# A change to a kernel

A Trainium2 kernel in Tile for eight cores. Each change is traced through the code before it is run; then its result is given, and at the end why.

## The inputs

From the reference program:

~~~python
D_MODEL = 1024
BATCH = 1
SEQ = 1024
DEPTH = 2
MEM_LEN = 256
N_EVEN = (DEPTH + 1) // 2
N_ODD = DEPTH // 2
EPS = 1e-6
A_HEADS = 4
A_WIDTH = D_MODEL // 2
HEAD_DIM = A_WIDTH // A_HEADS
IDX_HEADS = 16
IDX_DIM = 64
TOPK_MAX = 256
Q_BLOCK = 128
ROPE_THETA = 500000.0
POOL_WINDOWS = (2, 4, 8, 16)
B_WIDTH = D_MODEL - A_WIDTH
POOL_GROUP = B_WIDTH // len(POOL_WINDOWS)
AB_SIZES = (A_WIDTH, A_WIDTH, A_WIDTH, B_WIDTH, IDX_HEADS * IDX_DIM, IDX_HEADS, IDX_DIM)
IN_AB = sum(AB_SIZES)
AB_SPLITS = [int(s) for s in np.cumsum(AB_SIZES)[:-1]]
D_CONV = D_MODEL
CONV_WIDTH = 31
C_HEADS = 4
C_HEAD_DIM = D_MODEL // C_HEADS
D_FF = -(-8 * D_MODEL // (3 * 256)) * 256
kernel_name = 'hybrid_dsa_pool_conformer_trunk'
~~~

The reference program's inputs, by name, type and shape, before any split over the cores:

~~~text
x: bfloat16 [1, 1024, 1024]
mem: bfloat16 [1, 256, 1024]
norm_mix: bfloat16 [2, 1024]
norm_cross: bfloat16 [2, 1024]
norm_mem: bfloat16 [2, 1024]
norm_ffn: bfloat16 [2, 1024]
w_in_ab: bfloat16 [1, 1024, 3152]
a_q_norm: bfloat16 [1, 128]
a_k_norm: bfloat16 [1, 128]
pool_w: bfloat16 [1, 4, 128, 128]
pool_scale: bfloat16 [1, 512]
w_out_ab: bfloat16 [1, 1024, 1024]
conv_w_in: bfloat16 [1, 1024, 2048]
conv_b_in: bfloat16 [1, 2048]
conv_dw_w: bfloat16 [1, 31, 1024]
conv_dw_b: bfloat16 [1, 1024]
conv_ln_g: bfloat16 [1, 1024]
conv_ln_b: bfloat16 [1, 1024]
conv_w_out: bfloat16 [1, 1024, 1024]
cross_wq: bfloat16 [2, 1024, 1024]
cross_wk: bfloat16 [2, 1024, 1024]
cross_wv: bfloat16 [2, 1024, 1024]
cross_q_norm: bfloat16 [2, 256]
cross_k_norm: bfloat16 [2, 256]
cross_wo: bfloat16 [2, 1024, 1024]
ffn_w_gate: bfloat16 [2, 1024, 2816]
ffn_w_up: bfloat16 [2, 1024, 2816]
ffn_w_down: bfloat16 [2, 2816, 1024]
~~~

## The kernel

This version passes the check below. Parts that the changes do not touch are left out, as marked.

~~~python
import numpy as np
import concourse.bass as bass
from concourse import mybir
F32 = mybir.dt.float32
BF = mybir.dt.bfloat16
H16 = mybir.dt.float16
AF = mybir.ActivationFunctionType
OP = mybir.AluOpType
AX = mybir.AxisListType
PSUM = bass.MemoryType.PSUM
NEG = -1.0e30
EPS = 1e-6
ROUNDS = 12
D0 = 0.5006
def input_shard_spec():
    c8 = ("core_b", "hbm")
    a8 = ("core_a", "core_b", "hbm")
    return {
        "x": (None, a8, None),
        "cross_wk": ("core_a", None, c8),
        "cross_wv": ("core_a", None, c8),
        "norm_mem": ("core_a", None),
# ... lines 23 to 33 left out
    def cs(half):
        rot = 2 * half
        inv = (np.float32(500000.0) ** (-np.arange(half, dtype=np.float32) * np.float32(2.0) / np.float32(rot))).astype(np.float32)
        ang = (t[:, None] * inv[None, :]).astype(np.float32)
        return np.cos(ang.astype(np.float64)).astype(np.float32), np.sin(ang.astype(np.float64)).astype(np.float32)
# ... lines 39 to 52 left out
def kernel(tc, ins, outs):
# ... lines 54 to 60 left out
    with es:
        P = lambda name, bufs=1, **k: es.enter_context(tc.tile_pool(name=name, bufs=bufs, **k))
# ... lines 63 to 71 left out
        def big(shape, dtype=F32):
            return ps.tile(shape, dtype, name="big", tag="big")
        def one(shape, dtype=F32):
            return ps1.tile(shape, dtype, name="one", tag="one")
        def xst(dtype=F32):
            return wk2.tile([128, 512], dtype, name="xs", tag="xs", bufs=3)
        def small(n, name):
            return sm.tile([128, n], F32, name=name, tag=name)
        x_bf = con.tile([128, 1024], BF, name="x_bf")
        for hf in range(2):
            nc.sync.dma_start(out=x_bf[:, hf * 512:(hf + 1) * 512], in_=ins["x"][0, :, hf * 512:(hf + 1) * 512])
        ident = con.tile([128, 128], F32, name="ident")
        nc.scalar.dma_start(out=ident[:], in_=id_d[:, :])
        def gain(name, l, eng=None):
            t = gp.tile([128, 1024], BF, name="gain", tag="gain")
            (eng or nc.gpsimd).dma_start(out=t[:], in_=ins[name][l, :].partition_broadcast(128))
            return t
        g_mix0 = gain("norm_mix", 0, nc.scalar)
        W = ins["w_in_ab"][0, :, :].rearrange("(k p) n -> p k n", p=128)
        wik = con.tile([128, 8, 80], BF, name="wik")
        nc.sync.dma_start(out=wik[:], in_=W[:, :, 3072:3152])
        pidg = nc.gpsimd.partition_id()
        pids = nc.sync.partition_id()
        pidv = nc.vector.partition_id()
        tab = con.tile([128, 128], F32, name="tab")
        nc.gpsimd.dma_start(out=tab[:], in_=tab_d[bass.ds(pidg * 128, 128), :])
        def rowb(name, ap, n, dtype=BF, eng=None):
            t = con.tile([128, n], dtype, name=name)
            (eng or nc.gpsimd).dma_start(out=t[:], in_=ap.partition_broadcast(128))
            return t
        gk = rowb("gk", ins["a_k_norm"][0, :], 128)
        gq = rowb("gq", ins["a_q_norm"][0, :], 128)
        id_h = con.tile([128, 128], H16, name="id_h")
        id_b = con.tile([128, 128], BF, name="id_b")
        ones_c = con.tile([128, 1], BF, name="ones_c")
        nc.vector.memset(ones_c[:], 1.0)
        mhalf = con.tile([128, 16], F32, name="mhalf")
        nc.vector.memset(mhalf[:], -0.5)
        colrows = con.tile([128, 128], BF, name="colrows")
        h = con.tile([128, 1024], F32, name="h")
        ik_s = per.tile([128, 256], BF, name="ik_s")
        ik_a = per.tile([128, 8, 256], BF, name="ik_a")
        k_s = per.tile([128, 1024], BF, name="k_s")
        k_a = per.tile([128, 8, 1024], BF, name="k_a")
        v_s = per.tile([128, 512], H16, name="v_s")
        v_a = per.tile([128, 8, 512], H16, name="v_a")
        uh_s = per.tile([128, 64], H16, name="uh_s")
        uh_a = per.tile([128, 8, 64], H16, name="uh_a")
        xgB = per.tile([128, 8, 512], H16, name="xgB")
        yr = per.tile([128, 8, 128], H16, name="yr")
        mk_s = per.tile([128, 1024], BF, name="mk_s")
        mk_a = per.tile([128, 8, 1024], BF, name="mk_a")
        mv_s = per.tile([128, 512], H16, name="mv_s")
        mv_a = per.tile([128, 8, 512], H16, name="mv_a")
        GR = [list(range(8))]
        blk = {}
        def block(n, tiles):
            if "es" in blk:
                blk["es"].close()
            blk["es"] = es.enter_context(ExitStack())
            blk["cc"] = blk["es"].enter_context(tc.collective(replica_groups=GR, shared_outs=[t[:] for t in tiles], sems=n))
            blk["i"] = 0
        def sem():
            blk["i"] += 1
            return blk["cc"], blk["cc"].sems[blk["i"] - 1]
        block(6, (ik_a, k_a, v_a, uh_a, mk_a, mv_a))
        def gather(dst, src):
            cc, s = sem()
            inc = cc.remote_dma_broadcast_einops(dst, src, remote_sem=s, repeat="R p f -> S p R f")
            cc.wait_inc(s, inc, acquire=[dst])
        def a2a(dst, src):
            cc, s = sem()
            inc = cc.remote_dma_broadcast_einops(dst, src, remote_sem=s, rearrange="R P S F -> S P R F")
            cc.wait_inc(s, inc, acquire=[dst])
        def rsq(dst, src, mul, add):
            n = src.shape[1]
            t = sm.tile([128, 16], F32, name="rsq_t", tag="rsq_t")
            nc.vector.tensor_scalar(out=t[:, 0:n], in0=src, scalar1=mul, scalar2=add, op0=OP.mult, op1=OP.add)
            nc.gpsimd.tensor_tensor(out=dst, in0=t[:, 0:n], in1=mhalf[:, 0:n], op=OP.pow)
        def junk(n):
            t = wk2.tile([128, 1024], BF, name="junk", tag="junk", bufs=1)
            return t[:, 0:n]
        def row_rstd(src):
            ss = small(2, "ss")
            for hf in range(2):
                nc.scalar.activation(out=junk(512), in_=src[:, hf * 512:(hf + 1) * 512], func=AF.Square, scale=1.0 / 32.0, accum_out=ss[:, hf:hf + 1])
            t = small(1, "sst")
            nc.vector.tensor_scalar(out=t[:], in0=ss[:, 0:1], scalar1=ss[:, 1:2], scalar2=EPS, op0=OP.add, op1=OP.add)
            r = small(1, "rstd")
            nc.gpsimd.tensor_tensor(out=r[:], in0=t[:], in1=mhalf[:, 0:1], op=OP.pow)
            return r
        def evac(psrc, outs_, sl):
            if "hi" in outs_:
                d = sl(outs_["hi"])
                nc.scalar.copy(out=d, in_=psrc)
                nc.vector.tensor_tensor(out=sl(outs_["lo"]), in0=psrc, in1=d, op=OP.subtract)
            if "h16" in outs_:
                nc.scalar.copy(out=sl(outs_["h16"]), in_=psrc)
        def norm_T(src, gain, outs_, col0=0):
            rstd = row_rstd(src)
            for hf in range(2):
                xs = xst()
                nc.vector.scalar_tensor_tensor(out=xs[:], in0=src[:, hf * 512:(hf + 1) * 512], scalar=rstd[:],
                                               in1=gain[:, hf * 512:(hf + 1) * 512], op0=OP.mult, op1=OP.mult)
                pt = one([128, 4, 128])
                for c in range(4):
                    nc.tensor.transpose(pt[:, c, :], xs[:, c * 128:(c + 1) * 128], ident[:])
                evac(pt[:], outs_, lambda t: t[:, hf * 4:(hf + 1) * 4, col0:col0 + 128])
        def norm_G(src, gain, dsts):
            rstd = row_rstd(src)
            xs_ = wk2.tile([128, 1024], H16, name="p", tag="p")
            xg_ = wk2.tile([128, 8, 128], H16, name="pTs", tag="pTs")
            for hf in range(2):
                xs = xs_[:, hf * 512:(hf + 1) * 512]
                nc.vector.scalar_tensor_tensor(out=xs, in0=src[:, hf * 512:(hf + 1) * 512], scalar=rstd[:],
                                               in1=gain[:, hf * 512:(hf + 1) * 512], op0=OP.mult, op1=OP.mult)
                pt = one([128, 4, 128], H16)
                for c in range(4):
                    nc.tensor.transpose(pt[:, c, :], xs[:, c * 128:(c + 1) * 128], id_h[:])
                xg_s = xg_[:, hf * 4:(hf + 1) * 4, :]
                if hf == 0:
                    nc.scalar.copy(out=xg_s, in_=pt[:])
                else:
                    nc.vector.tensor_copy(out=xg_s, in_=pt[:])
                gather(dsts[hf][:], xg_s.rearrange("p a b -> p (a b)"))
        def wtile():
            return wp.tile([128, 4096], BF, name="w", tag="w")
        e0 = es.enter_context(ExitStack())
        L0 = e0.enter_context(tc.tile_pool(name="L0", bufs=1))
        acc = L0.tile([128, 1024], F32, name="acc")
        iqT = L0.tile([128, 16, 128], BF, name="iqT")
        qhi = L0.tile([128, 4, 128], BF, name="qhi")
        qlo = L0.tile([128, 4, 128], BF, name="qlo")
        abT = L0.tile([128, 8, 128], H16, name="abT")
        rsL = {n: L0.tile([128, 4], F32, name="rs_" + n) for n in "kq"}
        wts = L0.tile([128, 16], F32, name="wts")
        xhi = L0.tile([128, 8, 128], BF, name="xhi")
        xlo = L0.tile([128, 8, 128], BF, name="xlo")
        xe = xgB[:, 2:4, :].rearrange("p a (b c) -> p (a b) c", b=4)
        mb_ = L0.tile([128, 1024], F32, name="mb_")
        s16 = xgB[:, 4:6, :].rearrange("p a b -> p (a b)")
        j16 = xgB[:, 6:8, :].rearrange("p a b -> p (a b)")
        m16 = xgB[:, 0:2, :].rearrange("p a (b c) -> p (a b) c", b=4)
        poT = yr[:, 0:4, :]
        def f4(shape):
            return L0.tile(shape, F32, name="f4", tag="f4", bufs=3)
        def wcols(a, b, late=None):
            t = wtile()
            if late is not None:
                nc.vector.tensor_copy(out=t[:, 0:1], in_=late[:, 0:1])
            v = t[:].rearrange("p (k n) -> p k n", k=8)
            nc.sync.dma_start(out=v[:, :, 0:b - a], in_=W[:, :, a:b])
            return v
        norm_T(x_bf[:], g_mix0, {"hi": xhi, "lo": xlo})
        def proj(dst, wv, n):
            for si, s in enumerate([xhi, xlo]):
                for k in range(8):
                    nc.tensor.matmul(dst, lhsT=s[:, k, :], rhs=wv[:, k, 0:n], start=(si == 0 and k == 0), stop=(si == 1 and k == 7))
        def rope(x1, x2, half, c0, n, eng):
            cosv = tab[:, c0:c0 + half].unsqueeze(1).to_broadcast([128, n, half])
            sinv = tab[:, c0 + half:c0 + 2 * half].unsqueeze(1).to_broadcast([128, n, half])
            t1, t2, t3, t4 = [wk2.tile([128, n, half], F32, name="rt%d" % i, tag="rt%d" % i, bufs=1) for i in range(4)]
            eng.tensor_tensor(out=t1[:], in0=x1, in1=cosv, op=OP.mult)
            eng.tensor_tensor(out=t2[:], in0=x2, in1=sinv, op=OP.mult)
            eng.tensor_tensor(out=t3[:], in0=x2, in1=cosv, op=OP.mult)
            eng.tensor_tensor(out=t4[:], in0=x1, in1=sinv, op=OP.mult)
            eng.tensor_tensor(out=x1, in0=t1[:], in1=t2[:], op=OP.subtract)
            eng.tensor_tensor(out=x2, in0=t3[:], in1=t4[:], op=OP.add)
        pk = one([128, 80])
        proj(pk[:], wik, 80)
        nc.scalar.mul(out=wts[:], in_=pk[:, 0:16], mul=1.0 / 32.0)
        ikr = wk2.tile([128, 2, 64], F32, name="ikr", tag="ikr", bufs=1)
# ... lines 244 to 246 left out
        pt = one([128, 128])
        nc.tensor.transpose(pt[:], ikr[:].rearrange("p a b -> p (a b)"), ident[:])
        evac(pt[:], {"hi": ik_s, "lo": ik_s[:, 128:256]}, lambda t: t[:, 0:128])
        gather(ik_a[:], ik_s[:])
        def heads(w0, gain, normalize, dst_hi, dst_lo, name, late=None):
            wv = wcols(w0, w0 + 512, late)
            pp = one([128, 512])
            proj(pp[:], wv, 512)
            ssq = small(4, "ssq")
            for hh in range(4):
                nc.scalar.activation(out=junk(128), in_=pp[:, hh * 128:(hh + 1) * 128], func=AF.Square, accum_out=ssq[:, hh:hh + 1])
            rs = rsL[name]
            row = xst()[:].rearrange("p (a b) -> p a b", a=4)
            if normalize:
                rsq(rs[:], ssq[:], 1.0 / 128, EPS)
                for hh in range(4):
                    nc.vector.scalar_tensor_tensor(out=row[:, hh, :], in0=pp[:, hh * 128:(hh + 1) * 128], scalar=rs[:, hh:hh + 1],
                                                   in1=gain[:], op0=OP.mult, op1=OP.mult)
            else:
                rsq(rs[:], ssq[:], 1.0, 128 * EPS)
                nc.vector.tensor_tensor(out=row, in0=pp[:].rearrange("p (a b) -> p a b", a=4),
                                        in1=gain[:].unsqueeze(1).to_broadcast([128, 4, 128]), op=OP.mult)
            rope(row[:, :, 0:16], row[:, :, 16:32], 16, 0, 4, nc.vector)
            pt = one([128, 4, 128])
            for hh in range(4):
                nc.tensor.transpose(pt[:, hh, :], row[:, hh, :], ident[:])
            evac(pt[:], {"hi": dst_hi, "lo": dst_lo}, lambda t: t)
            return rs
        piq = big([128, 2, 512])
        for hf in range(2):
# ... lines 277 to 295 left out
        for mc in range(2):
            mb = L0.tile([128, 1024], BF, name="mem%d" % mc)
# ... lines 298 to 300 left out
        g_mem = gp.tile([128, 1024], BF, name="gain", tag="gain")
# ... lines 302 to 311 left out
        poolw = con.tile([128, 4, 128], BF, name="poolw")
# ... lines 313 to 317 left out
        for hh in range(16):
# ... lines 319 to 323 left out
            r = wk2.tile([128, 1024], F32, name="rel", tag="rel")
# ... lines 325 to 363 left out
        yc = wk2.tile([128, 1024], F32, name="rel", tag="rel")
# ... lines 365 to 393 left out
        U = f4([128, 4, 144])
# ... lines 395 to 401 left out
        gkq = L0.tile([128, 256], F32, name="gkq")
# ... lines 403 to 405 left out
        for mc in range(2):
            mb = mems[mc]
            mhi = L0.tile([128, 8, 128], BF, name="mhi", tag="mhi")
            mlo = L0.tile([128, 8, 128], BF, name="mlo", tag="mlo")
# ... lines 410 to 421 left out
            for d in range(2):
                nc.tensor.transpose(pt[:, d, :], kk[:, d * 128:(d + 1) * 128], ident[:])
            evac(pt[:], {"hi": kTh, "lo": kTl}, lambda t: t[:, :, mc * 128:(mc + 1) * 128])
            pv = one([128, 256])
            for k in range(8):
                nc.tensor.matmul(pv[:], lhsT=m16[:, k, :], rhs=wkvv[:, 1, k, :], start=(k == 0), stop=(k == 7))
            nc.scalar.copy(out=mv_s[:, mc * 256:(mc + 1) * 256], in_=pv[:])
        gather(mk_a[:], mk_s[:])
        gather(mv_a[:], mv_s[:])
        def logits(hh):
            pb = big([128, 1024])
            for hf in range(2):
                trip = [(qhi, 0), (qlo, 0), (qhi, 512)]
                for i, (qq, o) in enumerate(trip):
                    nc.tensor.matmul(pb[:, hf * 512:(hf + 1) * 512], lhsT=qq[:, hh, :],
                                     rhs=k_a[:, hf * 4:(hf + 1) * 4, o + hh * 128:o + (hh + 1) * 128], start=(i == 0), stop=(i == 2))
            return pb
        def softmax(hh, pb):
            lm = wk2.tile([128, 1024], F32, name="rel", tag="rel")
            mxh = small(1, "mxh")
            nc.vector.tensor_tensor_reduce(out=lm[:], in0=pb[:], in1=mb_[:], scale=1.0, scalar=-3.0e38, op0=OP.add, op1=OP.max, accum_out=mxh[:])
            nb = small(1, "nb")
            nc.vector.scalar_tensor_tensor(out=nb[:], in0=mxh[:], scalar=-1.0, in1=rq[:, hh:hh + 1], op0=OP.mult, op1=OP.mult)
            p = wk2.tile([128, 1024], H16, name="p", tag="p")
            s = small(1, "s")
            nc.scalar.activation(out=p[:], in_=lm[:], func=AF.Exp, bias=nb[:], scale=rq[:, hh:hh + 1], accum_out=s[:])
            return p, s
        def weighted(hh, p, s):
            ri = small(1, "ri")
            nc.vector.reciprocal(out=ri[:], in_=s[:])
            dg = wk2.tile([128, 128], H16, name="dg", tag="dg")
            nc.vector.tensor_scalar(out=dg[:], in0=id_h[:], scalar1=ri[:], scalar2=None, op0=OP.mult)
            pTs = wk2.tile([128, 8, 128], H16, name="pTs", tag="pTs")
            for b in range(2):
                pT = one([128, 4, 128])
                for c in range(4):
                    nc.tensor.matmul(pT[:, c, :], lhsT=p[:, (b * 4 + c) * 128:(b * 4 + c + 1) * 128], rhs=dg[:], start=True, stop=True)
                if b == 0:
                    nc.scalar.copy(out=pTs[:, 0:4, :], in_=pT[:])
                else:
                    nc.vector.tensor_copy(out=pTs[:, 4:8, :], in_=pT[:])
            pa = one([128, 128])
            for c in range(8):
                nc.tensor.matmul(pa[:], lhsT=v_a[:, c, hh * 128:(hh + 1) * 128], rhs=pTs[:, c, :], start=(c == 0), stop=(c == 7))
            nc.scalar.copy(out=abT[:, hh, :], in_=pa[:])
            return s
        pbs = [logits(hh) for hh in range(3)]
        sm_ = [softmax(0, pbs[0])]
        for hh in range(4):
            if hh == 0:
                pbs.append(logits(3))
            if hh < 3:
                sm_.append(softmax(hh + 1, pbs[hh + 1]))
            s = weighted(hh, *sm_[hh])
            if hh == 0:
                nc.vector.tensor_scalar(out=U[:, :, 0:16], in0=uh_a[:, bass.ds((pidv + 7) % 8, 1), :].rearrange("p a (g t) -> p (a g) t", g=4),
                                        scalar1=tab[:, 50:51], scalar2=None, op0=OP.mult)
                S1 = f4([128, 4, 144])
                S2 = f4([128, 4, 144])
                pe = nc.gpsimd
                pe.tensor_tensor(out=S1[:, :, 1:144], in0=U[:, :, 1:144], in1=U[:, :, 0:143], op=OP.add)
                pe.tensor_tensor(out=S2[:, 1:4, 3:144], in0=S1[:, 1:4, 3:144], in1=S1[:, 1:4, 1:142], op=OP.add)
                pe.tensor_tensor(out=S1[:, 2:4, 7:144], in0=S2[:, 2:4, 7:144], in1=S2[:, 2:4, 3:140], op=OP.add)
                pe.tensor_tensor(out=S2[:, 3:4, 15:144], in0=S1[:, 3:4, 15:144], in1=S1[:, 3:4, 7:136], op=OP.add)
                for g, S in enumerate([S1, S2, S1, S2]):
                    pe.tensor_tensor(out=S[:, g, 16:32], in0=S[:, g, 16:32], in1=tab[:, 64 + g * 16:80 + g * 16], op=OP.mult)
                    pe.tensor_scalar(out=S[:, g, 32:144], in0=S[:, g, 32:144], scalar1=1.0 / 2 ** (g + 1), scalar2=1.0, op0=OP.mult, op1=OP.mult)
                    pe.tensor_tensor(out=poT[:, g, :], in0=S[:, g, 16:144], in1=U[:, g, 16:144], op=OP.subtract)
        colp = one([128, 128], BF)
        nc.tensor.transpose(colp[:], colrows[:], id_b[:])
        cols = con.tile([128, 128], F32, name="cols")
        nc.scalar.copy(out=cols[:], in_=colp[:])
        py = one([128, 4, 128])
        for g in range(4):
            nc.tensor.matmul(py[:, g, :], lhsT=poolw[:, g, :], rhs=poT[:, g, :], start=True, stop=True)
        for g in range(4):
            nc.scalar.activation(out=abT[:, 4 + g, :], in_=py[:, g, :], func=AF.Copy, scale=cols[:, 19 + g:20 + g])
        def out_proj(srcT, wdram):
            acc_ = big([128, 1024])
            wr = wdram.rearrange("(k p) n -> p k n", p=128)
            for q in range(2):
                wt = wtile()
                wv_ = wt[:].rearrange("p (k n) -> p k n", k=4)
                nc.sync.dma_start(out=wv_, in_=wr[:, q * 4:(q + 1) * 4, :])
                for k in range(4):
                    for nh in range(2):
                        nc.tensor.matmul(acc_[:, nh * 512:(nh + 1) * 512], lhsT=srcT[:, q * 4 + k, :], rhs=wv_[:, k, nh * 512:(nh + 1) * 512],
                                         start=(q == 0 and k == 0), stop=(q == 1 and k == 3))
            for nh in range(2):
                nc.vector.tensor_tensor(out=h[:, nh * 512:(nh + 1) * 512], in0=acc_[:, nh * 512:(nh + 1) * 512], in1=h[:, nh * 512:(nh + 1) * 512], op=OP.add)
        block(16, (k_a, v_a, xgB, yr, mk_a))
        out_proj(abT, ins["w_out_ab"][0, :, :])
        e0.close()
        late = s
        act = P("act", reuse_waits="tile")
        xT = act.tile([128, 8, 128], H16, name="xT")
        hiT = act.tile([128, 8, 128], BF, name="hiT")
        loT = act.tile([128, 8, 128], BF, name="loT")
        hd = act.tile([128, 3, 1024], BF, name="hd")
        qTh = hd[:, 0, :].rearrange("p (a b) -> p a b", a=8)
        qTl = hd[:, 1, :].rearrange("p (a b) -> p a b", a=8)
        dgw = act.tile([128, 31, 128], H16, name="dgw")
        z = act.tile([128, 1056], H16, name="z")
        cvT = xT
        PIECES = [(0, 512), (512, 256), (768, 256)]
        sos = [act.tile([128, 8, f], BF, name="so%d" % i) for i, (_, f) in enumerate(PIECES)]
        k_f = k_a[:].rearrange("p a b -> p (a b)")
        mk_f = mk_a[:].rearrange("p a b -> p (a b)")
        def piece(flat, c0, f):
            return flat[:, c0 * 8:(c0 + f) * 8].rearrange("p (r f) -> p r f", r=8)
        nc.vector.memset(z[:, 0:30], 0.0)
        for j in range(31):
            (nc.gpsimd if j % 3 == 0 else nc.vector).tensor_scalar(out=dgw[:, j, :], in0=id_h[:], scalar1=cols[:, 32 + j:33 + j], scalar2=1.0, op0=OP.mult, op1=OP.mult)
        def cross(l):
            norm_T(h[:], gain("norm_cross", l), {"hi": hiT, "lo": loT})
            pq = big([128, 8, 128])
            wr = ins["cross_wq"][l, :, :].rearrange("(k p) n -> p k n", p=128)
            wts_ = []
            for q in range(2):
                wt = wtile()
                wv_ = wt[:].rearrange("p (k n) -> p k n", k=4)
                nc.sync.dma_start(out=wv_, in_=wr[:, q * 4:(q + 1) * 4, :])
                wts_.append(wv_)
            sq = wk2.tile([128, 8, 128], BF, name="junk", tag="junk", bufs=1)
            pss = one([128, 4])
            rs = small(4, "rsx")
            for c in range(8):
                for k in range(8):
                    for si, s in enumerate([hiT, loT]):
                        nc.tensor.matmul(pq[:, c, :], lhsT=wts_[k // 4][:, k % 4, c * 128:(c + 1) * 128], rhs=s[:, k, :],
                                         start=(k == 0 and si == 0), stop=(k == 7 and si == 1))
                if c % 4 == 3:
                    sl = slice(c - 3, c + 1)
                    nc.scalar.copy(out=qTh[:, sl, :], in_=pq[:, sl, :])
                    nc.vector.tensor_tensor(out=qTl[:, sl, :], in0=pq[:, sl, :], in1=qTh[:, sl, :], op=OP.subtract)
                    nc.scalar.activation(out=sq[:, sl, :], in_=pq[:, sl, :], func=AF.Square)
                    for hh in range(c // 2 - 1, c // 2 + 1):
                        for d in range(2):
                            nc.tensor.matmul(pss[:, hh:hh + 1], lhsT=sq[:, hh * 2 + d, :], rhs=ones_c[:], start=(d == 0), stop=(d == 1))
                    hs = slice(c // 2 - 1, c // 2 + 1)
                    rsq(rs[:, hs], pss[:, hs], 1.0, 256 * EPS)
            pl = big([128, 4, 256])
            for hh in range(4):
                sl = l * 4 + hh
                ops = [(d, qq, o) for d in range(2) for qq, o in ((qTh, 0), (qTl, 0), (qTh, 512))]
                for i, (d, qq, o) in enumerate(ops):
                    nc.tensor.matmul(pl[:, hh, :], lhsT=qq[:, hh * 2 + d, :], rhs=mk_a[:, sl, o + d * 256:o + (d + 1) * 256], start=(i == 0), stop=(i == 5))
            mxx = small(4, "mxx")
            nb = small(4, "nbx")
            p = wk2.tile([128, 4, 256], H16, name="p", tag="p")
            s = small(4, "sx")
            ri = small(4, "rix")
            pT = big([128, 8, 128])
            pTs = wk2.tile([128, 8, 128], H16, name="pTs", tag="pTs")
            po = big([128, 8, 128])
            for b in range(2):
                hs = slice(b * 2, b * 2 + 2)
                nc.vector.tensor_reduce(out=mxx[:, hs], in_=pl[:, hs, :], axis=AX.X, op=OP.max)
                nc.vector.scalar_tensor_tensor(out=nb[:, hs], in0=mxx[:, hs], scalar=-1.0, in1=rs[:, hs], op0=OP.mult, op1=OP.mult)
                for hh in range(b * 2, b * 2 + 2):
                    nc.scalar.activation(out=p[:, hh, :], in_=pl[:, hh, :], func=AF.Exp, bias=nb[:, hh:hh + 1], scale=rs[:, hh:hh + 1], accum_out=s[:, hh:hh + 1])
                nc.vector.reciprocal(out=ri[:, hs], in_=s[:, hs])
                for hh in range(b * 2, b * 2 + 2):
                    dg = wk2.tile([128, 128], H16, name="dg", tag="dg")
                    nc.vector.tensor_scalar(out=dg[:], in0=id_h[:], scalar1=ri[:, hh:hh + 1], scalar2=None, op0=OP.mult)
                    for m in range(2):
                        nc.tensor.matmul(pT[:, hh * 2 + m, :], lhsT=p[:, hh, m * 128:(m + 1) * 128], rhs=dg[:], start=True, stop=True)
                bs = slice(b * 4, b * 4 + 4)
                nc.scalar.copy(out=pTs[:, bs, :], in_=pT[:, bs, :])
                for hh in range(b * 2, b * 2 + 2):
                    for d in range(2):
                        for m in range(2):
                            nc.tensor.matmul(po[:, hh * 2 + d, :], lhsT=mv_a[:, l * 4 + hh, m * 256 + d * 128:m * 256 + (d + 1) * 128], rhs=pTs[:, hh * 2 + m, :], start=(m == 0), stop=(m == 1))
                nc.vector.tensor_copy(out=xT[:, bs, :], in_=po[:, bs, :])
            out_proj(xT, ins["cross_wo"][l, :, :])
        def xg(k, t):
            src = v_a if k < 4 else xgB
            return src[:, t * 4:(t + 1) * 4, (k % 4) * 128:(k % 4 + 1) * 128]
        def ffn(l):
            fg = fwp.tile([128, 8, 352], BF, name="fg", tag="fg")
            fu = fwp.tile([128, 8, 352], BF, name="fu", tag="fu")
            fd = fwp.tile([128, 3, 1024], BF, name="fd", tag="fd")
            if l == 0:
                for t in (fg, fu, fd):
                    nc.vector.tensor_copy(out=t[:, 0, 0:1], in_=late[:])
            nc.sync.dma_start(out=fg[:], in_=ins["ffn_w_gate"][l, :, :].rearrange("(k p) n -> p k n", p=128))
            nc.sync.dma_start(out=fu[:], in_=ins["ffn_w_up"][l, :, :].rearrange("(k p) n -> p k n", p=128))
            nc.sync.dma_start(out=fd[:, 0:2, :], in_=ins["ffn_w_down"][l, 0:256, :].rearrange("(f p) n -> p f n", p=128))
            nc.sync.dma_start(out=fd[0:96, 2, :], in_=ins["ffn_w_down"][l, 256:352, :])
            norm_G(h[:], gain("norm_ffn", l), (v_a, xgB))
            for c in range(3):
                m = 128 if c < 2 else 96
                pgs = [big([128, 2, 512]) for _ in range(2)]
                for kh in range(2):
                    for t in range(2):
                        for gi, wt in enumerate((fg, fu)):
                            for k in range(kh * 4, kh * 4 + 4):
                                nc.tensor.matmul(pgs[t][0:m, gi, :], lhsT=wt[:, k, c * 128:c * 128 + m], rhs=xg(k, t), start=(k == 0), stop=(k == 7))
                for t in range(2):
                    sg = xst()
                    nc.scalar.activation(out=sg[0:m, :], in_=pgs[t][0:m, 0, :], func=AF.Silu)
                    nc.vector.tensor_tensor(out=hd[0:m, c, t * 512:(t + 1) * 512], in0=pgs[t][0:m, 1, :], in1=sg[0:m, :], op=OP.mult)
            for i, (c0, f) in enumerate(PIECES):
                so = sos[i]
                for r2 in range(4):
                    pd = big([128, 2, 512])
                    for a in range(2):
                        for c in range(3):
                            m = 128 if c < 2 else 96
                            nc.tensor.matmul(pd[:, a, 0:f], lhsT=hd[0:m, c, (r2 * 2 + a) * 128:(r2 * 2 + a + 1) * 128], rhs=fd[0:m, c, c0:c0 + f],
                                             start=(c == 0), stop=(c == 2))
                    if r2 % 2 == 0:
                        nc.scalar.copy(out=so[:, r2 * 2:r2 * 2 + 2, :], in_=pd[:, :, 0:f])
                    else:
                        nc.vector.tensor_copy(out=so[:, r2 * 2:r2 * 2 + 2, :], in_=pd[:, :, 0:f])
                a2a(piece(k_f, c0, f), so[:])
            for i, (c0, f) in enumerate(PIECES):
                rv = piece(k_f, c0, f)
                pr = one([128, 512])
                for r in range(8):
                    nc.tensor.matmul(pr[:, 0:f], lhsT=id_b[:], rhs=rv[:, r, :], start=(r == 0), stop=(r == 7))
                if l == 0:
                    nc.vector.tensor_tensor(out=h[:, c0:c0 + f], in0=pr[:, 0:f], in1=h[:, c0:c0 + f], op=OP.add)
                else:
                    o_s = hiT[:].rearrange("p a b -> p (a b)")[:, c0:c0 + f]
                    nc.vector.tensor_tensor(out=o_s, in0=pr[:, 0:f], in1=h[:, c0:c0 + f], op=OP.add)
                    o_a = piece(mk_f, c0, f)
                    gather(o_a, o_s)
                    nc.sync.dma_start(out=out[0, :, c0:c0 + f].rearrange("(r p) f -> p r f", r=8), in_=o_a)
        cross(0)
        ffn(0)
        wc_r = ins["conv_w_in"][0, :, :].rearrange("(k p) n -> p k n", p=128)
        cwin = wtile()[:, 0:2048].rearrange("p (k a n) -> p k a n", k=8, a=2)
        for i in range(2):
            nc.sync.dma_start(out=cwin[:, :, i, :], in_=wc_r[:, :, bass.ds(pids * 128 + i * 1024, 128)])
        norm_G(h[:], gain("norm_mix", 1), (v_a, xgB))
        pgs = [big([128, 2, 512]) for _ in range(2)]
        for kh in range(2):
            for t in range(2):
                for gi in (1, 0):
                    for k in range(kh * 4, kh * 4 + 4):
                        nc.tensor.matmul(pgs[t][:, gi, :], lhsT=cwin[:, k, gi, :], rhs=xg(k, t), start=(k == 0), stop=(k == 7))
        for t in range(2):
            sg = xst()
            nc.scalar.activation(out=sg[:], in_=pgs[t][:, 1, :], func=AF.Sigmoid, bias=cols[:, 17:18])
            nc.vector.scalar_tensor_tensor(out=z[:, 30 + t * 512:30 + (t + 1) * 512], in0=pgs[t][:, 0, :], scalar=cols[:, 16:17], in1=sg[:], op0=OP.add, op1=OP.mult)
        py = big([128, 2, 512])
        ys = wk2.tile([128, 8, 128], H16, name="pTs", tag="pTs")
        for t in range(2):
            for j in range(31):
                nc.tensor.matmul(py[:, t, :], lhsT=dgw[:, j, :], rhs=z[:, t * 512 + j:t * 512 + j + 512], start=(j == 0), stop=(j == 30))
            nc.vector.tensor_scalar(out=ys[:, t * 4:(t + 1) * 4, :].rearrange("p a b -> p (a b)"), in0=py[:, t, :], scalar1=cols[:, 18:19], scalar2=None, op0=OP.add)
        a2a(yr[:], ys[:])
        pt16 = one([128, 1024], H16)
        for c in range(8):
            nc.tensor.transpose(pt16[:, c * 128:(c + 1) * 128], yr[:, c, :], id_h[:])
        st = act.tile([128, 2, 6], F32, name="st")
        yt = wk2.tile([128, 1024], F32, name="rel", tag="rel")
# ... lines 680 to 682 left out
        mv = act.tile([128, 2], F32, name="mv")
        nc.vector.bn_aggr(out=mv[:], in_=st[:])
        rl = small(1, "rl")
        rsq(rl[:], mv[:, 1:2], 1.0, EPS)
        xs = wk2.tile([128, 1024], H16, name="p", tag="p")
        pt2 = one([128, 8, 128], H16)
        for hf in range(2):
            nc.vector.tensor_scalar(out=xs[:, hf * 512:(hf + 1) * 512], in0=yt[:, hf * 512:(hf + 1) * 512], scalar1=mv[:, 0:1], scalar2=rl[:], op0=OP.subtract, op1=OP.mult)
            for c in range(hf * 4, hf * 4 + 4):
                nc.tensor.transpose(pt2[:, c, :], xs[:, c * 128:(c + 1) * 128], id_h[:])
            for c in range(hf * 4, hf * 4 + 4):
                nc.scalar.activation(out=cvT[:, c, :], in_=pt2[:, c, :], func=AF.Silu, scale=cols[:, c:c + 1], bias=cols[:, 8 + c:9 + c])
        out_proj(cvT, ins["conv_w_out"][0, :, :])
        cross(1)
        ffn(1)
~~~

## The check

Each version is built for the chip and then run in the instruction-level simulator with its race detector on. The run must end, and the outputs must be finite and agree with the reference within bounds. A version can fail by a data race, a semaphore race, a deadlock, NaN or inf, wrong values, a read of memory that it has not written, or a refusal by the build. The simulator fills memory that was never written with NaN and refuses most reads of bytes that still belong to an earlier tile. Tile gives a tile its slot at its first write; tiles of one tag take their slots in the order in which the code first writes them, while other ready work may be reordered; a deadlock over slots is found when the kernel is built.

## Change 1, to the kernel above

~~~diff
--- before.py
+++ after.py
@@ -151,14 +151,15 @@
         def junk(n):
             t = wk2.tile([128, 1024], BF, name="junk", tag="junk", bufs=1)
             return t[:, 0:n]
-        def row_rstd(src):
-            ss = small(2, "ss")
-            for hf in range(2):
-                nc.scalar.activation(out=junk(512), in_=src[:, hf * 512:(hf + 1) * 512], func=AF.Square, scale=1.0 / 32.0, accum_out=ss[:, hf:hf + 1])
+        HALVES = ((0, 512), (512, 512))
+        def row_rstd(src, parts=HALVES):
+            ss = small(4, "ss")
+            for i, (c0, f) in enumerate(parts):
+                nc.scalar.activation(out=junk(f), in_=src[:, c0:c0 + f], func=AF.Square, scale=1.0 / 32.0, accum_out=ss[:, i:i + 1])
             t = small(1, "sst")
-            nc.vector.tensor_scalar(out=t[:], in0=ss[:, 0:1], scalar1=ss[:, 1:2], scalar2=EPS, op0=OP.add, op1=OP.add)
+            nc.vector.tensor_scalar(out=t[:], in0=ss[:, 0:1], scalar1=ss[:, 1:2], scalar2=(ss[:, 2:3] if len(parts) == 3 else 0.0), op0=OP.add, op1=OP.add)
             r = small(1, "rstd")
-            nc.gpsimd.tensor_tensor(out=r[:], in0=t[:], in1=mhalf[:, 0:1], op=OP.pow)
+            nc.gpsimd.tensor_scalar(out=r[:], in0=t[:], scalar1=EPS, scalar2=-0.5, op0=OP.add, op1=OP.pow)
             return r
         def evac(psrc, outs_, sl):
             if "hi" in outs_:
@@ -167,8 +168,8 @@
                 nc.vector.tensor_tensor(out=sl(outs_["lo"]), in0=psrc, in1=d, op=OP.subtract)
             if "h16" in outs_:
                 nc.scalar.copy(out=sl(outs_["h16"]), in_=psrc)
-        def norm_T(src, gain, outs_, col0=0):
-            rstd = row_rstd(src)
+        def norm_T(src, gain, outs_, col0=0, parts=HALVES):
+            rstd = row_rstd(src, parts)
             for hf in range(2):
                 xs = xst()
                 nc.vector.scalar_tensor_tensor(out=xs[:], in0=src[:, hf * 512:(hf + 1) * 512], scalar=rstd[:],
@@ -177,8 +178,9 @@
                 for c in range(4):
                     nc.tensor.transpose(pt[:, c, :], xs[:, c * 128:(c + 1) * 128], ident[:])
                 evac(pt[:], outs_, lambda t: t[:, hf * 4:(hf + 1) * 4, col0:col0 + 128])
-        def norm_G(src, gain, dsts):
-            rstd = row_rstd(src)
+        xgq = [t[:].rearrange("p a b -> p (a b)")[:, q * 2048:(q + 1) * 2048].rearrange("p (r f) -> p r f", r=8) for t in (v_a, xgB) for q in range(2)]
+        def norm_G(src, gain, parts=HALVES):
+            rstd = row_rstd(src, parts)
             xs_ = wk2.tile([128, 1024], H16, name="p", tag="p")
             xg_ = wk2.tile([128, 8, 128], H16, name="pTs", tag="pTs")
             for hf in range(2):
@@ -193,7 +195,8 @@
                     nc.scalar.copy(out=xg_s, in_=pt[:])
                 else:
                     nc.vector.tensor_copy(out=xg_s, in_=pt[:])
-                gather(dsts[hf][:], xg_s.rearrange("p a b -> p (a b)"))
+                for q in range(2):
+                    gather(xgq[hf * 2 + q], xg_s[:, q * 2:q * 2 + 2, :].rearrange("p a b -> p (a b)"))
         def wtile():
             return wp.tile([128, 4096], BF, name="w", tag="w")
         e0 = es.enter_context(ExitStack())
@@ -496,21 +499,24 @@
             nc.tensor.matmul(py[:, g, :], lhsT=poolw[:, g, :], rhs=poT[:, g, :], start=True, stop=True)
         for g in range(4):
             nc.scalar.activation(out=abT[:, 4 + g, :], in_=py[:, g, :], func=AF.Copy, scale=cols[:, 19 + g:20 + g])
-        def out_proj(srcT, wdram):
+        def out_proj(srcT, wdram, korder=()):
             acc_ = big([128, 1024])
             wr = wdram.rearrange("(k p) n -> p k n", p=128)
+            wts_ = []
             for q in range(2):
                 wt = wtile()
                 wv_ = wt[:].rearrange("p (k n) -> p k n", k=4)
                 nc.sync.dma_start(out=wv_, in_=wr[:, q * 4:(q + 1) * 4, :])
-                for k in range(4):
-                    for nh in range(2):
-                        nc.tensor.matmul(acc_[:, nh * 512:(nh + 1) * 512], lhsT=srcT[:, q * 4 + k, :], rhs=wv_[:, k, nh * 512:(nh + 1) * 512],
-                                         start=(q == 0 and k == 0), stop=(q == 1 and k == 3))
+                wts_.append(wv_)
+            order = [(nh, k) for nh in range(2) for k in korder] if len(korder) == 8 else [(nh, k) for k in range(4) for nh in range(2)] + [(nh, k) for nh in range(2) for k in range(4, 8)]
+            first, last = korder[0] if len(korder) == 8 else 0, korder[-1] if len(korder) == 8 else 7
+            for nh, k in order:
+                nc.tensor.matmul(acc_[:, nh * 512:(nh + 1) * 512], lhsT=srcT[:, k, :], rhs=wts_[k // 4][:, k % 4, nh * 512:(nh + 1) * 512],
+                                 start=(k == first), stop=(k == last))
             for nh in range(2):
                 nc.vector.tensor_tensor(out=h[:, nh * 512:(nh + 1) * 512], in0=acc_[:, nh * 512:(nh + 1) * 512], in1=h[:, nh * 512:(nh + 1) * 512], op=OP.add)
-        block(16, (k_a, v_a, xgB, yr, mk_a))
-        out_proj(abT, ins["w_out_ab"][0, :, :])
+        block(22, (k_a, v_a, xgB, yr, mk_a))
+        out_proj(abT, ins["w_out_ab"][0, :, :], korder=(4, 5, 6, 7, 0, 1, 2, 3))
         e0.close()
         late = s
         act = P("act", reuse_waits="tile")
@@ -521,17 +527,16 @@
         qTh = hd[:, 0, :].rearrange("p (a b) -> p a b", a=8)
         qTl = hd[:, 1, :].rearrange("p (a b) -> p a b", a=8)
         dgw = act.tile([128, 31, 128], H16, name="dgw")
+        id_2 = act.tile([128, 128], H16, name="id_2")
         z = act.tile([128, 1056], H16, name="z")
         cvT = xT
-        PIECES = [(0, 512), (512, 256), (768, 256)]
+        PIECES = [(0, 512), (512, 384), (896, 128)]
         sos = [act.tile([128, 8, f], BF, name="so%d" % i) for i, (_, f) in enumerate(PIECES)]
         k_f = k_a[:].rearrange("p a b -> p (a b)")
         mk_f = mk_a[:].rearrange("p a b -> p (a b)")
         def piece(flat, c0, f):
             return flat[:, c0 * 8:(c0 + f) * 8].rearrange("p (r f) -> p r f", r=8)
         nc.vector.memset(z[:, 0:30], 0.0)
-        for j in range(31):
-            (nc.gpsimd if j % 3 == 0 else nc.vector).tensor_scalar(out=dgw[:, j, :], in0=id_h[:], scalar1=cols[:, 32 + j:33 + j], scalar2=1.0, op0=OP.mult, op1=OP.mult)
         def cross(l):
             norm_T(h[:], gain("norm_cross", l), {"hi": hiT, "lo": loT})
             pq = big([128, 8, 128])
@@ -545,6 +550,17 @@
             sq = wk2.tile([128, 8, 128], BF, name="junk", tag="junk", bufs=1)
             pss = one([128, 4])
             rs = small(4, "rsx")
+            pl = big([128, 4, 256])
+            def logits2(b):
+                for hh in range(b * 2, b * 2 + 2):
+                    for d in range(2):
+                        nc.tensor.matmul(pss[:, hh:hh + 1], lhsT=sq[:, hh * 2 + d, :], rhs=ones_c[:], start=(d == 0), stop=(d == 1))
+                hs = slice(b * 2, b * 2 + 2)
+                rsq(rs[:, hs], pss[:, hs], 1.0, 256 * EPS)
+                for hh in range(b * 2, b * 2 + 2):
+                    ops = [(d, qq, o) for d in range(2) for qq, o in ((qTh, 0), (qTl, 0), (qTh, 512))]
+                    for i, (d, qq, o) in enumerate(ops):
+                        nc.tensor.matmul(pl[:, hh, :], lhsT=qq[:, hh * 2 + d, :], rhs=mk_a[:, l * 4 + hh, o + d * 256:o + (d + 1) * 256], start=(i == 0), stop=(i == 5))
             for c in range(8):
                 for k in range(8):
                     for si, s in enumerate([hiT, loT]):
@@ -555,17 +571,9 @@
                     nc.scalar.copy(out=qTh[:, sl, :], in_=pq[:, sl, :])
                     nc.vector.tensor_tensor(out=qTl[:, sl, :], in0=pq[:, sl, :], in1=qTh[:, sl, :], op=OP.subtract)
                     nc.scalar.activation(out=sq[:, sl, :], in_=pq[:, sl, :], func=AF.Square)
-                    for hh in range(c // 2 - 1, c // 2 + 1):
-                        for d in range(2):
-                            nc.tensor.matmul(pss[:, hh:hh + 1], lhsT=sq[:, hh * 2 + d, :], rhs=ones_c[:], start=(d == 0), stop=(d == 1))
-                    hs = slice(c // 2 - 1, c // 2 + 1)
-                    rsq(rs[:, hs], pss[:, hs], 1.0, 256 * EPS)
-            pl = big([128, 4, 256])
-            for hh in range(4):
-                sl = l * 4 + hh
-                ops = [(d, qq, o) for d in range(2) for qq, o in ((qTh, 0), (qTl, 0), (qTh, 512))]
-                for i, (d, qq, o) in enumerate(ops):
-                    nc.tensor.matmul(pl[:, hh, :], lhsT=qq[:, hh * 2 + d, :], rhs=mk_a[:, sl, o + d * 256:o + (d + 1) * 256], start=(i == 0), stop=(i == 5))
+                if c == 5:
+                    logits2(0)
+            logits2(1)
             mxx = small(4, "mxx")
             nb = small(4, "nbx")
             p = wk2.tile([128, 4, 256], H16, name="p", tag="p")
@@ -595,8 +603,7 @@
                 nc.vector.tensor_copy(out=xT[:, bs, :], in_=po[:, bs, :])
             out_proj(xT, ins["cross_wo"][l, :, :])
         def xg(k, t):
-            src = v_a if k < 4 else xgB
-            return src[:, t * 4:(t + 1) * 4, (k % 4) * 128:(k % 4 + 1) * 128]
+            return xgq[k // 2][:, t * 4:(t + 1) * 4, (k % 2) * 128:(k % 2 + 1) * 128]
         def ffn(l):
             fg = fwp.tile([128, 8, 352], BF, name="fg", tag="fg")
             fu = fwp.tile([128, 8, 352], BF, name="fu", tag="fu")
@@ -608,7 +615,7 @@
             nc.sync.dma_start(out=fu[:], in_=ins["ffn_w_up"][l, :, :].rearrange("(k p) n -> p k n", p=128))
             nc.sync.dma_start(out=fd[:, 0:2, :], in_=ins["ffn_w_down"][l, 0:256, :].rearrange("(f p) n -> p f n", p=128))
             nc.sync.dma_start(out=fd[0:96, 2, :], in_=ins["ffn_w_down"][l, 256:352, :])
-            norm_G(h[:], gain("norm_ffn", l), (v_a, xgB))
+            norm_G(h[:], gain("norm_ffn", l))
             for c in range(3):
                 m = 128 if c < 2 else 96
                 pgs = [big([128, 2, 512]) for _ in range(2)]
@@ -621,6 +628,14 @@
                     sg = xst()
                     nc.scalar.activation(out=sg[0:m, :], in_=pgs[t][0:m, 0, :], func=AF.Silu)
                     nc.vector.tensor_tensor(out=hd[0:m, c, t * 512:(t + 1) * 512], in0=pgs[t][0:m, 1, :], in1=sg[0:m, :], op=OP.mult)
+                    if l == 0 and c == 0 and t == 0:
+                        gate_ = small(1, "gate")
+                        nc.vector.tensor_scalar(out=gate_[:], in0=sg[:, 0:1], scalar1=3.0e38, scalar2=None, op0=OP.is_gt)
+                        nc.vector.tensor_scalar(out=id_2[:], in0=id_h[:], scalar1=gate_[:], scalar2=None, op0=OP.add)
+                        for j in range(31):
+                            (nc.gpsimd if j % 3 == 0 else nc.vector).tensor_scalar(out=dgw[:, j, :], in0=id_2[:], scalar1=cols[:, 32 + j:33 + j], scalar2=1.0, op0=OP.mult, op1=OP.mult)
+            tl = small(1, "tl")
+            nc.scalar.activation(out=tl[0:96, :], in_=sg[0:96, 0:1], func=AF.Square)
             for i, (c0, f) in enumerate(PIECES):
                 so = sos[i]
                 for r2 in range(4):
@@ -654,7 +669,7 @@
         cwin = wtile()[:, 0:2048].rearrange("p (k a n) -> p k a n", k=8, a=2)
         for i in range(2):
             nc.sync.dma_start(out=cwin[:, :, i, :], in_=wc_r[:, :, bass.ds(pids * 128 + i * 1024, 128)])
-        norm_G(h[:], gain("norm_mix", 1), (v_a, xgB))
+        norm_G(h[:], gain("norm_mix", 1), PIECES)
         pgs = [big([128, 2, 512]) for _ in range(2)]
         for kh in range(2):
             for t in range(2):
~~~

### Trace

1. The hunks, in the diff's order.
 - `row_rstd`: `ss` grows to 4 columns; parts list; `EPS` moves to a GpSimd `tensor_scalar` add/pow.
 - `norm_T`: passes `parts` on.
 - `xgq` and `norm_G`: four quarter views of `v_a` and `xgB`; two gathers per half, so four semaphores per call.
 - `out_proj`: both `w` tiles are loaded first, and the matmul order becomes a list over two `big` banks.
 - `block(22, ...)` replaces 16.
 - `id_2` is new in `act`; `PIECES` becomes 512/384/128; the early `dgw` loop goes.
 - `cross`: `logits2(b)` runs after c == 5 and after the loop, over `pss`, `pl`, `rs`.
 - `xg`: indexes `xgq`.
 - `ffn`: `gate_`, `id_2` and `dgw` are written at l = 0, c = 0, t = 0; an activation writes `tl`.
 - The mix `norm_G` takes `PIECES`.

2. `row_rstd`. With `HALVES`, i = 0, 1 write `ss[:, 0:1]` and `ss[:, 1:2]`; `scalar2` is 0.0, so column 2 is not read. With `PIECES`, (0,512), (512,384), (896,128) write columns 0, 1, 2, and `scalar2=ss[:, 2:3]` reads a written column. The widths sum to 1024, and `junk(f)` is at most 512 of 1024. Two pointer scalars must share a dtype, as the Trainium skill's page on DVE scalar operands states; both are F32. The GpSimd operands `r` and `t` are `sm` tiles in SBUF, and both its scalars are immediates. `pow` already ran on this engine as `tensor_tensor`. The Trainium skill does not list which ALU operations GpSimd takes in `tensor_scalar`, so a small doubt stays. The value is (sum + EPS)^-0.5, as before.

3. Does the quarter layout agree between writer and reader? `v_a` flat is 4096 columns, so q = 0 is 0:2048 and q = 1 is 2048:4096, each viewed as [8, 256]. The list order is v_a/0, v_a/1, xgB/0, xgB/1, matching `xgq[hf * 2 + q]`. For hf = 0, q = 0 the source is chunks 0, 1; for hf = 1, q = 1 it is chunks 6, 7. Reader: k = 0 takes `xgq[0]` columns 0:128; k = 3 takes `xgq[1]` columns 128:256; k = 7 takes `xgq[3]` columns 128:256. The source is [128, 256] and the destination [128, 8, 256], so the pattern "R p f -> S p R f" fits. The right-hand operand is [128, 4, 128], giving 512 outputs: one bank. Layouts agree.

4. Is 22 the right semaphore count? `ffn(0)`: 4 gathers + 3 a2a = 7. Mix `norm_G`: 4, total 11. `a2a(yr)`: 12. `ffn(1)`: 4 + 3 + 3 = 10, total 22. The last index is `sems[21]`, and within this block each is used by one transfer, so no wait can be met by another transfer of this block.

5. Can a later quarter gather overwrite `v_a` on a core still reading it? Mix gathers need `rstd`, which needs all three `ss` columns, hence all of `h`, hence all three a2a pieces from all eight cores. Each core sends a piece only after every `hd` chunk that the piece's matmuls read, and those chunks follow all `xg` reads. For `ffn(1)`, gathers follow `a2a(yr)`, whose senders read `z`, produced after their `xg` reads. The chain holds for every quarter. Within `norm_G`, hf = 1 writes `xg_` 4:8 while the sends read 0:4: disjoint.

6. `PIECES`. The flat ranges are 0:4096, 4096:7168, 7168:8192 of 8192: no overlap, in bounds. `sos` is 8·(512 + 384 + 128)·2 = 16384 bytes, equal to the old sum. `pd[:, a, 0:384]` stays in one bank, as does `pr[:, 0:384]`. The a2a of `ffn(1)` reuses `k_a` after every core's `pr` reads, by the chain of step 5. The final gathers overwrite `mk_a`; each sender first has a2a pieces from all cores, which follow their `cross(1)`.

7. `out_proj`. With `korder` (4..7, 0..3): order is nh 0 then nh 1; `first` = 4, `last` = 3. For nh = 0, k = 4 starts bank 0, k = 3 stops it; likewise bank 1. `wts_[k // 4][:, k % 4, ...]` for k = 4 is tile 1, row 0. With the default: k 0..3 alternate banks, then 4..7 for each bank; start at k = 0, stop at k = 7. Each bank gets one start, so no `first_mm` clears another open group. Is there a slot cycle with two `w` tiles live? `cross` already keeps two `wq` tiles live through c = 0 (k runs 0..7), so at least two slots exist, and the earlier tiles' readers precede in program order. `cwin` is read before the convolution's `out_proj`. No cycle.

8. `cross`. At c = 3, `qTh`, `qTl`, `sq` slices 0:4 are written; `logits2(0)` after c = 5 reads hh 0, 1, slices 0..3. After the loop, `logits2(1)` reads slices 4..7, written at c = 7. Could a start clear live sums? `pq` groups c = 4, 5 are complete when `logits2(0)` runs, and `pss` and `pl` are other tiles in other banks. `pl` hh 0, 1 fill its first bank and hh 2, 3 the second; groups finish one at a time. `pss` column 2's start clears bits, not data, by the Trainium skill's PSUM page, and columns 0, 1 are complete. The big tiles' first writes remain `pq`, `pl`, `pT`, `po`, `acc_`, so the slot sequence is the same. `sq` holds the single `junk` slot until `logits2(1)`, and no other `junk` tile is first written before then.

9. `gate_` and `dgw`. At c = 0 `sg` has all 128 rows written. A Silu value is not above 3.0e38, so `gate_` is 0 and `id_2 = id_h`. For j = 0, 15, 30 GpSimd writes, otherwise VectorE; all 31 rows are written in `ffn(0)`, and the only readers are the convolution's matmuls. `cols` is written before `out_proj`. All operands are SBUF.

10. `tl`. After c = 2, `sg` is the t = 1 tile with rows 0:96 written; the read is `sg[0:96, 0:1]`, in bounds. Nothing reads `tl`. It adds one reader to an `xs` slot before release: no cycle.

11. Space: `id_2` adds 256 bytes per partition, and the new tags `gate` and `tl` a few small padded slots more. The total cannot be formed because pool lines are left out; the growth is small.

12. No fault was found. The riskiest new access is the quartered remote write into `v_a` during the mix norm; it closes because `rstd` needs `h`, and each core sends its a2a pieces for `h` only after its `xg` reads. What remains is the GpSimd add/pow form and unseen space. The forecast is a pass.

Verdict before the run: it passes the check (chance of passing: 84 in 100).

### Result

The version was refused by the build.

~~~text
AssertionError: tensor_scalar on nc.gpsimd: op0=add and op1=pow must each be one of bypass, add, subtract, mult, max, min, is_equal, is_gt, is_ge, is_le, is_lt, the Pool engine's TENSOR_SCALAR op set (neuron-cc: NCC_IXCG966 "Instruction engine check failed (Pool)"; a bit-vector op pair is a Vector-engine-only form there, NCC_IBIR766). not_equal and the bit-vector ops run on nc.vector.tensor_scalar; divide, pow, mod and abs_max on neither engine's tensor_scalar
~~~

## Trying a fix

The message refuses a `tensor_scalar` on `nc.gpsimd` with `op0=add` and `op1=pow`: its list for that engine has no `pow`. The only printed call of that form is in `row_rstd`, `nc.gpsimd.tensor_scalar(out=r[:], in0=t[:], scalar1=EPS, scalar2=-0.5, op0=OP.add, op1=OP.pow)`. Step 2 left it as a doubt. The change needed `scalar2` of the Vector sum for `ss[:, 2:3]`, so it moved `EPS` into the power instruction and turned an accepted `tensor_tensor` power into this form. The Vector engine offers no way out, since the message bars `pow` there too. A repair must add `EPS` separately and raise to -0.5 by `tensor_tensor` with `mhalf`. `rsq` does exactly that, for one column too, as `rl` shows. The new `dgw` pair, mult and mult, is in the list; no other printed line repeats the slip.

~~~diff
--- before.py
+++ after.py
@@ -160,5 +160,5 @@
             nc.vector.tensor_scalar(out=t[:], in0=ss[:, 0:1], scalar1=ss[:, 1:2], scalar2=(ss[:, 2:3] if len(parts) == 3 else 0.0), op0=OP.add, op1=OP.add)
             r = small(1, "rstd")
-            nc.gpsimd.tensor_scalar(out=r[:], in0=t[:], scalar1=EPS, scalar2=-0.5, op0=OP.add, op1=OP.pow)
+            rsq(r[:], t[:], 1.0, EPS)
             return r
         def evac(psrc, outs_, sl):
~~~

`rsq` computes t * 1.0 + EPS on VectorE and then the power on GpSimd by `tensor_tensor`, a form the passing kernel already builds. The two-part and three-part sums both get `EPS` once. No new tag appears: `rsq_t` is shared and each use is read at once, so no slot cycle should arise. The build stopped early, so the 22 semaphores, the quartered gathers, the reordered `cross` and unseen space remain untested; steps 3 to 8 argue for them, which supports a pass. Chance of passing: 85 in 100.

The patched version passed the check.

The run confirms that the refusal is gone and that the version passes the check, though it was not run on a chip. The patch cures the fault; it adds one VectorE instruction per call. `EPS` could instead be added on GpSimd before a `tensor_tensor` power. "A repair must" is too strong: a `Sqrt` and `reciprocal` also give the value. The pair in "The new `dgw` pair" is old; its loop moved, and it now reads `id_2` instead of `id_h`. Space is argued in step 11, not in "steps 3 to 8".

## Why change 1 failed

The operations that an engine accepts depend on the instruction form, and both operations of a `tensor_scalar` must be in that form's set; the rule comes from the build's message. Before the change the power stood in a `tensor_tensor` with `mhalf`, and `EPS` in the VectorE add. Moving `EPS` back alone would not have sufficed: `pow` also had to leave `tensor_scalar`.

On a chip. The build refuses this version, so no program exists and nothing reaches a chip.

The trace in hindsight. Step 2 went wrong. It noted that "`pow` already ran on this engine as `tensor_tensor`", let "a small doubt stay" about the new form, and went on as if an operation accepted in one instruction were accepted in another. The message prints the exact set, but the code pointed at it: both power computations, in `rsq` and `row_rstd`, use `tensor_tensor` against `mhalf`, a constant tile filled with -0.5. A scalar exponent would have made that tile needless. Step 12 named this form as one of two remaining risks, yet called a remote write the riskiest new access.

Step 9 also miscounted the engines: `j % 3 == 0` gives GpSimd the eleven rows j = 0, 3, ..., 30, not only 0, 15 and 30, though all 31 rows are written as it says. Step 7 inferred two `w` slots from `cross` without the pool line, which is sound because the first version, with both tiles live there, passes. Step 5 rests its chain on remote sends waiting for their sources, which holds. The patched version keeps the counts of steps 4 and 6, and they stand: 22 semaphores, 8192 columns, 16384 bytes for `sos`.

To carry over. When a change moves an operation such as `pow` into another instruction form, check it against the operation set of that form on that engine. A constant tile kept only to feed the two-tensor form is a warning that the scalar form may be refused.
